# A change to a kernel

A Trainium2 kernel in raw Bass. Each change is traced through the code before it is run; then its result is given, and at the end why.

## The inputs

From the reference program:

~~~python
D_MODEL = 1024
BATCH = 1
SEQ = 256
DEPTH = 2
CTX_LEN = 256
GRID_W = 64
HEAD_DIM = 64
A_Q_HEADS = 6
A_KV_HEADS = 2
F_GROUPS = 4
F_GROUP_CH = 64
C_Q_HEADS = 6
C_KV_HEADS = 2
WINDOW = 128
Q_BLOCK = 128
ROPE_THETA = 10000.0
AXIS_ROT = HEAD_DIM // 2
D_FF = -(-8 * D_MODEL // (3 * 256)) * 256
NORM_EPS = 1e-6
NEG_INF = -1e30
Q_A_W = A_Q_HEADS * HEAD_DIM
KV_A_W = A_KV_HEADS * HEAD_DIM
F_W = F_GROUPS * F_GROUP_CH
Q_C_W = C_Q_HEADS * HEAD_DIM
KV_C_W = C_KV_HEADS * HEAD_DIM
IN_WIDTH = Q_A_W + 2 * KV_A_W + F_W + Q_C_W + 2 * KV_C_W
MIX_WIDTH = Q_A_W + F_W + Q_C_W
RMS_EPS = 1e-6
N_BRANCH = 3
A_HEADS = 6
A_WIDTH = A_HEADS * HEAD_DIM
A_BLOCK = 256
A_TOPK = 3
A_QCHUNK = 32
B_HEADS = 6
B_WIDTH = B_HEADS * HEAD_DIM
B_KV_DIM = HEAD_DIM
B_TOPK = 256
B_IDX_HEADS = 4
B_IDX_DIM = HEAD_DIM
B_QCHUNK = 128
C_GROUPS = ((128, 1), (512, 4), (2048, 16))
C_SLOTS = 4
C_HEADS = C_SLOTS * len(C_GROUPS)
C_WIDTH = C_SLOTS * HEAD_DIM
C_BLOCK = 128
def setup_inputs(seed=0):
    out = dict(first_inputs(seed))
    for name, value in second_inputs(seed + 1).items():
        if name != "x":
            out[name + "_2"] = value
    return out
def setup_inputs(seed=0):
    import zlib
    import numpy as np
    out = dict(_drawn_inputs(seed))
    spreads = {}
    factors = {'b_ada': 2.869,
     'g_mix': 3.531,
     'q_norm': 8.0,
     'k_norm': 8.0,
     'sink': 8.0,
     'norm_g_2': 3.952,
     'final_norm_g_2': 2.824}
    for name, (base, spread) in spreads.items():
        noise = np.random.default_rng([zlib.crc32(name.encode()), seed]).standard_normal(out[name].shape)
        drawn = base * np.exp(spread * noise) if base else spread * noise
        out[name] = jnp.asarray(drawn.astype(out[name].dtype))
    for name, factor in factors.items():
        out[name] = (out[name] * factor).astype(out[name].dtype)
    return out
~~~

## The kernel

This version passes the check below. Parts that the changes do not touch are left out, as marked.

~~~python
from contextlib import ExitStack
import numpy as np
import concourse.bass as bass
from concourse import mybir
ALU = mybir.AluOpType
ACT = mybir.ActivationFunctionType
AX = mybir.AxisListType
F32 = mybir.dt.float32
F32R = mybir.dt.float32r
P = 128
D = 1024
KC = D // P
HD = 64
SEQ = 256
NT = SEQ // P
DEPTH = 2
# ... lines 17 to 22 left out
EPS = 1e-6
SCALE = HD ** -0.5
# ... lines 25 to 32 left out
    def next(self, sem, k=1):
        self.n[id(sem)] = self.n.get(id(sem), 0) + k
        return self.n[id(sem)]
    def now(self, sem):
        return self.n.get(id(sem), 0)
# ... lines 38 to 42 left out
FV_A, FV_F, FV_C = 0, 128, 384
# ... lines 44 to 63 left out
def proj_jobs(blocks, tiles, kv_tiles=()):
# ... lines 65 to 68 left out
            lo = 384 if t in kv_tiles and blk["kind"] == "qk" else 0
            out.append((b, t, lo, w))
    return out
def build_program(nc, a, consts, out):
    ctx = ExitStack()
    with ctx:
# ... lines 75 to 81 left out
        def within(name, of, at, shape, dt=F32):
            return nc.alloc_sbuf_tensor_at(name, shape, dt, offset=where[of] + at)
        def sem(name):
            return ctx.enter_context(nc.semaphore(name))
        where = {}
        resid = sb("resid", [P, 2 * NT, D])
        scr = sb("scr", [P, 2 * NT, D])
        hTh = sb("hTh", [P, KC, 4 * P], F32R)
        hTl = sb("hTl", [P, KC, 4 * P], F32R)
# ... lines 91 to 95 left out
        work = sb("work", [P, 5376])
        ident = sb("ident", [P, P])
        sel = sb("sel", [P, 2 + 2 * P])
# ... lines 99 to 103 left out
        gates = sb("gates", [P, 2, 2, D])
        rows64 = sb("rows64", [64, P])
        brows = sb("brows", [96, P])
        cols = sb("cols", [P, 64])
        csil = sb("csil", [P, KC, 32])
        bcols = sb("bcols", [P, 96])
        mod = sb("mod", [P, DEPTH, 6, KC, 2])
        scl = sb("scl", [P, DEPTH, 2, KC, 2])
        modp = sb("modp", [P, 4, 2])
        qkg = sb("qkg", [P, 2, DEPTH, HD])
        snk = sb("snk", [P, 12])
        snk8 = sb("snk8", [P, 12])
        zero = sb("zero", [P, 1])
        zrow = sb("zrow", [1, 32])
        mhalf = sb("mhalf", [P, 8])
        iw16 = sb("iw16", [P, NT, 4])
        rstd = sb("rstd", [P, 4])
        ss = sb("ss", [P, 4])
# ... lines 122 to 128 left out
        rsin = within("rsin", "scr", 8192, [P, 512])
# ... lines 130 to 139 left out
        score = work[:, 0:2304].rearrange("p (s n) -> p s n", s=3)
        pT = work[:, 2304:5376].rearrange("p (s c q) -> p s c q", s=2, c=6)
        isc = work[:, 0:512].rearrange("p (t n) -> p t n", t=2)
# ... lines 143 to 148 stand in the diff
        masks2 = gates[:, 0, :, :].rearrange("p b (m t n) -> p (b m) t n", m=2, t=NT)
# ... lines 150 to 156 stand in the diff
            return [x[:, n % SPLIT, 0:(UNIT // w) * w].rearrange("p (k w) -> p k w", w=w) for x in (wh, wl)]
        consts_loaded = sem("consts_loaded")
        late_loaded = sem("late_loaded")
        unit_loaded = [sem(f"unit_loaded{i}") for i in range(RING)]
        out_stored = sem("out_stored")
# ... lines 162 to 167 left out
        ada_half = sem("ada_half")
        ada_sum = sem("ada_sum")
# ... lines 170 to 181 stand in the diff
        prod_done = sem("prod_done")
        row_squares = sem("row_squares")
        resid_ready = sem("resid_ready")
# ... lines 185 to 187 left out
        group_done = sem("group_done")
        evac_act = sem("evac_act")
        evac_dve = sem("evac_dve")
# ... lines 191 to 209 left out
        gu_done = sem("gu_done")
        silu_ready = sem("silu_ready")
        actv_ready = sem("actv_ready")
        down_done = sem("down_done")
        ysum_done = sem("ysum_done")
# ... lines 215 to 217 left out
        final_ready = sem("final_ready")
        dve_chain = sem("dve_chain")
        pool_chain = sem("pool_chain")
        act_chain = sem("act_chain")
        X, C = (0, 1), (2, 3)
# ... lines 223 to 228 left out
        def tiles_of(l):
            return X + C if l == 0 else X
# ... lines 231 to 297 left out
        split_of = {}
# ... lines 299 to 316 left out
        for step, l in program:
# ... lines 318 to 329 left out
                tiles = tiles_of(l) if step == "wout1" else X
# ... lines 331 to 349 left out
            if step == "ffn":
# ... lines 351 to 356 left out
                for kind, i in order:
# ... lines 358 to 360 left out
                    else:
                        w = a["w_gate"] if kind == "g" else a["w_up"]
                        plan([(raw3(len(units), 256), kview(w[l], 0, 8, 256 * i, 256 * i + 256))],
                             gu_done, plan_count.next(gu_done, 2))
# ... lines 365 to 384 stand in the diff
                    sp.wait_ge(*units[u - RING][1])
                for dst, src in loads:
                    sp.dma_start(dst, src).then_inc(unit_loaded[u % RING], 16)
# ... lines 388 to 400 left out
            for l in range(DEPTH):
# ... lines 402 to 406 left out
                with sp.Fori(0, 5) as j:
                    for n in range(6):
                        i, kind, v = 1 + n // 3, n % 3, u + n
                        sp.wait_ge(lo_ready, split_of[v - RING] + 1 + 6 * j)
                        if kind == 2:
                            dst, src = raw3(v, 1024), w_down[:, bass.ds(2 * (i - 1) + 4 * j, 2), :]
                        else:
                            dst, src = raw3(v, 256), (w_gate, w_up)[kind][:, :, bass.ds(256 * i + 512 * j, 256)]
                        sp.dma_start(dst, src).then_inc(unit_loaded[v % RING], 16)
                u += 30
            while u < len(units):
                if u == ffn_first[1][0] + 35:
                    sp.wait_ge(gates_free, 1)
                    sp.dma_start(gates[:, 1, 0, :], a["g_final"].partition_broadcast(P)).then_inc(late_loaded, 16)
                    sp.dma_start(gates[:, 1, 1, :], a["final_norm_g_2"].partition_broadcast(P)).then_inc(late_loaded, 16)
# ... lines 422 to 430 stand in the diff
            unit = [0]
            pj = [0]
            freed = {}
            tpn, scn, ovn = [0], [0], [0]
            def bank(b):
                if b in freed:
                    pe.wait_ge(*freed.pop(b))
                return ps[b]
            def arrive(u):
                pe.wait_ge(*loaded(u))
            def have_parts(u):
                pe.wait_ge(lo_ready, split_of[u] + 1)
            def product(o, left, right, first, last):
# ... lines 444 to 450 stand in the diff
                n = ada_n[0]
                o = bank(n % 2)
                gate = b // 2 in (2, 5)
                for k in range(KC):
                    if k % 4 == 0:
                        arrive(unit[0] + k // 4)
                    mm = pe.matmul(o[32 * (k % 4):32 * (k % 4) + 32, :], csil[:, k, :],
                                   raw3(unit[0] + k // 4, 512)[:, k % 4, :],
                                   start=(k < 4), stop=(k > 4), skip_group_check=True)
                    if k % 4 == 3:
                        mm.then_inc(ada_half, 1)
# ... lines 462 to 474 left out
            def ada_spread(b, n, row_value):
# ... lines 476 to 485 left out
                else:
                    for x in range(4):
                        mm = pe.transpose(o[:, P * x:P * x + P], adar[:, n % 2, P * x:P * x + P], ident[:, :])
                    mm.then_inc(ada_spread_done, 1)
                freed[2] = (ada_kept, c.next(ada_kept))
            ada_n = [0]
            def ada(blocks):
                waiting = []
                for blk in blocks:
                    waiting.append(ada_sums(*blk))
                    if len(waiting) == 2:
                        ada_spread(*waiting.pop(0))
                    yield
# ... lines 499 to 515 stand in the diff
                o = bank(b)
                hi, lo = parts(split_of[u], 256)
                for k in range(k0, k1):
                    mm = product(o[:, 0:SEQ], (hi[:, k, P * f:P * f + P], lo[:, k, P * f:P * f + P]), rhs(k),
                                 k == k0, k == k1 - 1)
                mm.then_inc(group_done, 1)
                freed[b] = (free, c.next(free))
            def wide(u, groups, w, free, between=None, ring=WIDE, fresh=False):
                banks = []
                for hf in range(2):
                    have_parts(u + hf)
                    hi, lo = parts(split_of[u + hf], w)
                    for n, (lhs, c0, c1) in enumerate(groups):
# ... lines 529 to 537 stand in the diff
                            mm.then_inc(group_done, 1)
                            freed[banks[n]] = (free, c.next(free))
                    if hf == 0:
# ... lines 541 to 550 stand in the diff
                o = bank(b)
                for n in range(n_chunks):
                    mm = pe.transpose(o[:, P * n:P * n + P], source(n), ident[:, :])
                mm.then_inc(tp_done, 1)
# ... lines 555 to 639 left out
            def ffn(l):
                tiles = tiles_of(l)
                nt = len(tiles)
                n_col = P * nt
                f0 = ffn_first[l][0]
                s0, p0, a0, y0 = c.now(silu_ready), c.now(prod_done), c.now(actv_ready), c.now(ysum_done)
                for b in list(freed):
                    bank(b)
                def gate_up(u, i, j):
                    for kind in range(2):
                        pe.wait_ge(lo_ready, split_of[u + kind] + 1 + 6 * j)
# ... lines 651 to 665 stand in the diff
                    hi, lo = parts(split_of[u], 1024)
                    for n, t in enumerate(tiles):
                        for hf in range(2):
                            x = 2 * n + hf
                            if x >= 4 or i > 0:
                                pe.wait_ge(ysum_done, y0 + 2 * nt * i + x - 3 + 4 * nt * j)
                            for f in range(2):
                                s = i % 2
                                mm = product(ps[4 + x % 4][:, :],
# ... lines 675 to 677 left out
                            mm.then_inc(down_done, 1)
                def two(i, j):
                    for e in range(2):
# ... lines 681 to 687 stand in the diff
                down(f0 + 32, 10, 0)
                unit[0] = f0 + 33
# ... lines 690 to 711 left out
            for step, l in program:
                if step == "ada":
                    pe.wait_ge(csil_ready, 1)
# ... lines 715 to 725 stand in the diff
                    proj(FIRST_BLOCKS, jobs1(l), WIDE)
                if step == "proj2":
                    index_turns[0] = c.now(tp_evac) + 4
# ... lines 729 to 734 stand in the diff
                    for _ in GATE_UNITS:
# ... lines 736 to 738 left out
                if step == "wout1":
                    pe.wait_ge(mix_split, c.now(ov_evac))
                    pe.wait_ge(mixT_ready, c.now(mixT_ready))
                    wout(tiles_of(l), lambda n, t: mixT(n, P * t, P * t + P, False))
                if step == "merge2":
                    pe.wait_ge(mix_split, c.now(ov_evac))
# ... lines 745 to 758 left out
        @block.scalar
# ... lines 760 to 781 stand in the diff
                while n_split[0] < min(n_used[0] + SPLIT, barriers[passed[0]]):
                    w = n_split[0]
                    u, m, _, _ = splits[w]
                    act.wait_ge(*loaded(u))
                    if w >= SPLIT:
                        act.wait_ge(*splits[w - SPLIT][2:])
                    act.activation(wh[:, w % SPLIT, 0:m], raw[:, u % RING, 0:m], ACT.Copy).then_inc(hi_ready, 1)
                    n_split[0] += 1
            def evac_group(dst, src, fn=ACT.Copy, ring=PJ):
                act.wait_ge(group_done, c.next(group_done))
# ... lines 792 to 832 left out
            def attention(heads, ada_steps=None):
                us = [(h, n, u) for h in heads for n, u in enumerate(h["units"])]
                for i in range(len(us) + 2):
# ... lines 836 to 850 left out
                    if i >= 2:
# ... lines 852 to 856 left out
                        for c0 in range(0, len(ch), 4):
                            part = ch[c0:c0 + 4]
                            step_ = part[1] - part[0] if len(part) > 1 else 1
                            dst = pT[:, hn % 2, part[0]:part[-1] + 1:step_, P * n:P * n + P]
# ... lines 861 to 863 left out
            def fourier(l):
                for t0 in ((0, 2) if l == 0 else (0,)):
                    for cc in range(2):
                        act.wait_ge(four_done, c.next(four_done))
                        act.activation(four[:, 0, :], ps[0][:, :], ACT.Copy).then_inc(four_evac, 1)
# ... lines 869 to 879 stand in the diff
                a0 = c.now(actv_ready)
                def lead(u, j):
                    w = split_of[u]
# ... lines 883 to 885 left out
                    act.wait_ge(s, v + (8 if s is gu_done else 4 * nt) * j)
                    act.activation(wh[:, w % SPLIT, :], raw[:, u % RING, :], ACT.Copy).then_inc(hi_ready, 1)
                def silu(i, j):
                    for f in range(2):
                        act.wait_ge(gu_done, g0 + 4 * i + f + 1 + 8 * j)
# ... lines 891 to 905 left out
                c.next(actv_ready, 22)
# ... lines 907 to 922 stand in the diff
                    proj(SECOND_BLOCKS, jobs2, False)
                if step == "att1":
# ... lines 925 to 932 stand in the diff
                if step == "gates2":
# ... lines 934 to 941 left out
                if step == "merge2":
                    pj[0] = 0
                    act.wait_ge(ov_evac, OV1 + 8 * (l + 1))
                    for p in range(4):
# ... lines 946 to 953 left out
                        c.next(group_done, 6)
                        c.next(evac_dve, 6)
                        n_used[0] += 1
# ... lines 957 to 963 stand in the diff
            pj, scn = [0], [0]
            def link(ins):
                ins.then_inc(dve_chain, 1)
                dve.wait_ge(dve_chain, c.next(dve_chain))
            def own(ins, s):
                ins.then_inc(s, 1)
                dve.wait_ge(s, c.next(s))
            n_split, n_used, passed = [0], [0], [1]
            def split_ahead():
                while n_split[0] < min(n_used[0] + SPLIT, barriers[passed[0]]):
                    rest(splits[n_split[0]][0], 0)
                    n_split[0] += 1
            def rest(u, j):
                w = split_of[u]
                m = splits[w][1]
# ... lines 979 to 989 stand in the diff
                dve.wait_ge(ada_sum, c.next(ada_sum))
# ... lines 991 to 995 left out
            def ada_keep(la, b):
                k, hf = b // 2, b % 2
# ... lines 998 to 1003 left out
                link(dve.tensor_reduce(modp[:, :, :], ps[2][:, :].rearrange("p (n q j) -> p n j q", n=4, q=4)[:, :, 0:2, :],
                                       AX.X, ALU.add))
                r = 48 * la + 4 * b
                own(dve.tensor_tensor(mod[:, la, k, 4 * hf:4 * hf + 4, :], modp[:, :, :],
# ... lines 1008 to 1017 stand in the diff
                    ada_take(blk[1])
                    waiting.append(blk)
                    if len(waiting) == 2:
                        ada_keep(*waiting.pop(0))
                    yield
# ... lines 1023 to 1060 stand in the diff
                    blk = blocks[b]
                    c.next(evac_act)
# ... lines 1063 to 1223 left out
            def group_bank(ring):
                dve.wait_ge(group_done, c.next(group_done))
# ... lines 1226 to 1228 left out
            def wout(tiles, gated):
                pj[0] = 0
                for hf in range(2):
                    n_used[0] += 1
                    split_ahead()
                    for t in tiles:
# ... lines 1235 to 1243 stand in the diff
                    split_ahead()
            def ffn(l):
                tiles = tiles_of(l)
                nt = len(tiles)
                f0, g0, d0 = ffn_first[l]
                s0, p0, a0, y0 = c.now(silu_ready), c.now(prod_done), c.now(actv_ready), c.now(ysum_done)
# ... lines 1250 to 1265 left out
                def add_down(i, j):
                    for n, t in enumerate(tiles):
                        for hf in range(2):
                            x = 2 * n + hf
                            dve.wait_ge(down_done, d0 + 2 * nt * i + x + 1 + 4 * nt * j)
                            if i > 0:
                                dve.wait_ge(ysum_done, y0 + 2 * nt * (i - 1) + x + 1 + 4 * nt * j)
                            y = scr[:, t, 512 * hf:512 * hf + 512]
                            dve.tensor_tensor(y, ps[4 + x % 4][:, :], y, ALU.add).then_inc(ysum_done, 1)
                def two(i, j):
                    for e in range(2):
# ... lines 1277 to 1281 left out
                        add_down(i + e - 1, j)
                rest(f0 + 2, 0)
                up(0, 0)
# ... lines 1285 to 1304 stand in the diff
                n = (t + 1) * P
                acc = isc[:, t, 0:n]
# ... lines 1307 to 1322 left out
            def merge(l):
                pj[0] = 0
                for p in range(4):
# ... lines 1326 to 1331 left out
                    for f in range(2):
                        k = 2 * p + f
                        m, x = mval[:, 0, :], mval[:, 1, :]
                        for br in range(3):
                            o = group_bank(WIDE)
                            if f == 0 and br == 0:
                                dve.wait_ge(evac_act, c.now(evac_act))
# ... lines 1339 to 1342 left out
                        link(dve.tensor_copy(mmh[:, k, :], m))
                        own(dve.tensor_tensor(mml[:, k, :], m, mmh[:, k, :].bitcast(F32), ALU.subtract),
                            merged_ready)
# ... lines 1346 to 1372 stand in the diff
                    c.next(group_done, len(jobs1(l)))
                if step == "proj2":
# ... lines 1375 to 1385 left out
                if step == "att2":
                    dve.wait_ge(evac_act, c.now(evac_act))
# ... lines 1388 to 1396 left out
                if step == "final":
# ... lines 1398 to 1404 stand in the diff
            pool.memset(csil[:, :, :], 0.0).then_inc(setup_pool, 1)
            pool.memset(zero[:, :], 0.0).then_inc(setup_pool, 1)
            pool.memset(mhalf[:, :], -0.5).then_inc(setup_pool, 1)
# ... lines 1408 to 1417 stand in the diff
                    blk = blocks[b]
                    c.next(evac_act)
                    if blk["kind"] != "qk":
                        continue
                    s = nq % 2
                    src = rs[:, s, lo:hi]
                    nh = (hi - lo) // HD
                    if blk["norm"]:
                        pool.wait_ge(evac_act, c.now(evac_act))
# ... lines 1427 to 1433 left out
                    if t in X:
                        if blk["norm"]:
                            pool.wait_ge(hnormed, c.next(hnormed))
                        else:
                            pool.wait_ge(evac_act, c.now(evac_act))
# ... lines 1439 to 1446 left out
                    elif blk["norm"]:
                        c.next(hnormed)
# ... lines 1449 to 1463 stand in the diff
                    proj(SECOND_BLOCKS, jobs2, False)
                if step == "gates2":
# ... lines 1466 to 1472 stand in the diff
    sel = np.zeros((P, 2 + 2 * P), f)
    for j in range(2):
        sel[p % 32 == j, j] = 1
# ... lines 1476 to 1508 left out
def kernel(**inputs):
# ... lines 1510 to 1513 left out
    arrays, args, consts = {}, {}, {}
    for name in _INS:
        arr = np.ascontiguousarray(inputs[name])
        arrays[f"in_{name}"] = arr
        args[name] = nc.dram_tensor(f"in_{name}", arr.shape, _mybir.dt.from_np(arr.dtype), kind="ExternalInput").ap()
    for name, arr in tables().items():
        arrays[f"const_{name}"] = arr
        consts[name] = nc.dram_tensor(f"const_{name}", arr.shape, F32, kind="ExternalInput").ap()
# ... lines 1522 to 1525 left out
~~~

## The check

Each version is built for the chip and then run in the instruction-level simulator with its race detector on. The run must end, and the outputs must be finite and agree with the reference within bounds. A version can fail by a data race, a semaphore race, a deadlock, NaN or inf, wrong values, a read of memory that it has not written, or a refusal by the build. The simulator fills memory that was never written with NaN and refuses most reads of bytes that still belong to an earlier tile. The race detector takes semaphore waits and drains, with what follows from them, as order. Queue order serves between TensorE's matmuls and transposes, except in the row-tile case below; on another engine it does not order a compute instruction's write after an earlier compute instruction's read, whatever the distance. It also counts as data races, when nothing orders them, two engines on one PSUM bank and 32-partition quadrant, reads included; two matmuls from different row tiles of one tiling mode into one bank and quadrant; and two Pool instructions in which different Q7 cores both read or both write the same 16 partitions, the cores being counted from each operand's start partition. A wait on an engine's compute instruction covers its earlier compute instructions. Most reads of SBUF or PSUM bytes last written under another tensor's name are refused, padding included.

## Change 1, to the kernel above

~~~diff
--- before.py
+++ after.py
@@ -143,6 +143,7 @@
         itmp = work[:, 512:768]
         bmask = wmask
         hval = work[:, 0:1024].rearrange("p (s n) -> p s n", s=2)
+        wtmp = work[:, 0:512]
         mgate = work[:, 0:3072].rearrange("p (s g n) -> p s g n", s=2, g=6)
         mtmp = work[:, 3072:3328]
         gsil = scr[:, 2:4, :].rearrange("p t (c n) -> p (t c) n", n=SEQ)
@@ -150,7 +151,7 @@
         grow = gates[:, 1, :, :]
         ps = [ctx.enter_context(nc.psum_tensor(f"ps{i}", [P, 512], F32)) for i in range(8)]
         PJ, SC, TP, OV = (0, 1, 2), (3, 4), (5, 6), 7
-        WIDE = (0, 1, 2, 3, 4)
+        WIDE = (4, 0, 1, 2, 3)
         def raw3(u, w):
             return raw[:, u % RING, 0:(UNIT // w) * w].rearrange("p (k w) -> p k w", w=w)
         def parts(n, w):
@@ -170,12 +171,12 @@
         ada_row = sem("ada_row")
         ada_spread_done = sem("ada_spread_done")
         ada_kept = sem("ada_kept")
-        ms_ready = sem("ms_ready")
+        early_loaded = sem("early_loaded")
+        mod_ready = sem("mod_ready")
         rstd_ready = sem("rstd_ready")
         xn_ready = sem("xn_ready")
         xnT_done = sem("xnT_done")
         hT_ready = sem("hT_ready")
-        hval_ready = sem("hval_ready")
         hTh_ready = sem("hTh_ready")
         hi_ready = sem("hi_ready")
         lo_ready = sem("lo_ready")
@@ -365,20 +366,19 @@
         barriers.append(len(splits))
         def loaded(u):
             return unit_loaded[u % RING], sum(16 * len(units[v][0]) for v in range(u % RING, u + 1, RING))
-        N_CONST = len(consts)
         block = ctx.enter_context(nc.Block())
         @block.sync
         def _(sp):
-            def load(dst, src):
-                sp.dma_start(dst, src).then_inc(consts_loaded, 16)
-            load(rows64[0:8, :], a["c"].rearrange("a (k p) -> (a k) p", p=P))
-            load(rows64[8:16, :], a["c_ctx"].rearrange("(k p) -> k p", p=P))
-            load(rows64[16:32, :], a["g_mix"].rearrange("l (k p) -> (l k) p", p=P))
-            load(rows64[32:48, :], a["g_ffn"].rearrange("l (k p) -> (l k) p", p=P))
-            load(rows64[48:64, :], a["norm_g_2"].rearrange("l (k p) -> (l k) p", p=P))
-            load(ident[:, :], consts["ident"])
-            load(sel[:, :], consts["sel"])
-            load(brows[:, :], a["b_ada"].rearrange("l (k p) -> (l k) p", p=P))
+            def load(dst, src, arrived=consts_loaded):
+                sp.dma_start(dst, src).then_inc(arrived, 16)
+            load(rows64[0:8, :], a["c"].rearrange("a (k p) -> (a k) p", p=P), early_loaded)
+            load(rows64[8:16, :], a["c_ctx"].rearrange("(k p) -> k p", p=P), early_loaded)
+            load(rows64[16:32, :], a["g_mix"].rearrange("l (k p) -> (l k) p", p=P), early_loaded)
+            load(rows64[32:48, :], a["g_ffn"].rearrange("l (k p) -> (l k) p", p=P), early_loaded)
+            load(rows64[48:64, :], a["norm_g_2"].rearrange("l (k p) -> (l k) p", p=P), early_loaded)
+            load(ident[:, :], consts["ident"], early_loaded)
+            load(sel[:, :], consts["sel"], early_loaded)
+            load(brows[:, :], a["b_ada"].rearrange("l (k p) -> (l k) p", p=P), early_loaded)
             def load_unit(u):
                 loads, _ = units[u]
                 if u >= RING:
@@ -422,9 +422,10 @@
                     sp.dma_start(gates[:, 0, :, :], consts["masks2"]).then_inc(late_loaded, 16)
                 load_unit(u)
                 u += 1
-            sp.wait_ge(final_ready, 1)
-            sp.dma_start(out[0].rearrange("(t p) d -> p t d", p=P), scr[:, 0:2, :]).then_inc(out_stored, 16)
-            sp.wait_ge(out_stored, 16)
+            for t in X:
+                sp.wait_ge(final_ready, t + 1)
+                sp.dma_start(out[0].rearrange("(t p) d -> p t d", p=P)[:, t, :], scr[:, t, :]).then_inc(out_stored, 16)
+            sp.wait_ge(out_stored, 32)
         @block.tensor
         def _(pe):
             c = Count()
@@ -444,7 +445,7 @@
                 pe.matmul(o, left[0], right[0], start=first, stop=False)
                 pe.matmul(o, left[0], right[1], start=False, stop=False)
                 return pe.matmul(o, left[1], right[0], start=False, stop=last)
-            pe.wait_ge(consts_loaded, 16 * N_CONST_ALL)
+            pe.wait_ge(early_loaded, 16 * N_EARLY)
             pe.transpose(ps[0][:, 0:64], rows64[:, :], ident[0:64, 0:64])
             pe.transpose(ps[0][:, 64:160], brows[:, :], ident[0:96, 0:96]).then_inc(setup_pe, 1)
             def ada_sums(la, b):
@@ -499,17 +500,24 @@
                 while waiting:
                     ada_spread(*waiting.pop(0))
                 yield
-            def norm(tiles, col0):
-                for k in range(KC):
-                    o = bank(k % 3)
-                    if k == 0:
-                        pe.wait_ge(xn_ready, c.next(xn_ready, len(tiles)))
-                    for n, t in enumerate(tiles):
-                        mm = pe.transpose(o[:, P * n:P * n + P], scr[:, t, P * k:P * k + P], ident[:, :])
+            def turn_rows(s, banks):
+                pe.wait_ge(xn_ready, c.next(xn_ready, 2))
+                for kk in range(KC // 2):
+                    b = banks[kk % len(banks)]
+                    o = bank(b)
+                    for x in range(4):
+                        k, t = 2 * kk + x // 2, 2 * s + x % 2
+                        mm = pe.transpose(o[:, P * x:P * x + P], scr[:, t, P * k:P * k + P], ident[:, :])
                     mm.then_inc(xnT_done, 1)
-                    freed[k % 3] = (hval_ready, c.next(hval_ready))
+                    freed[b] = (hT_ready, c.next(hT_ready))
+            def norm(streams, banks):
                 row0[0] = c.now(hT_ready)
-                c.next(hT_ready, KC)
+                turn_rows(0, banks)
+                if streams == 2:
+                    later.append(lambda: turn_rows(1, (5, 6, 7)))
+            def second_stream():
+                if later:
+                    later.pop()()
             def narrow(u, k0, k1, f, rhs, free):
                 b = WIDE[pj[0] % 5]
                 pj[0] += 1
@@ -529,9 +537,11 @@
                         if hf == 0:
                             banks.append(ring[pj[0] % len(ring)])
                             pj[0] += 1
+                            if fresh and n == 2:
+                                second_stream()
                             bank(banks[n])
                         for k in range(4):
-                            rows_at(4 * hf + k, fresh and n == 0)
+                            rows_at(n // 2, 4 * hf + k, fresh and n % 2 == 0)
                             mm = product(ps[banks[n]][:, 0:c1 - c0], lhs(4 * hf + k), (hi[:, k, c0:c1], lo[:, k, c0:c1]),
                                          hf == 0 and k == 0, hf == 1 and k == 3)
                         if hf == 1:
@@ -541,10 +551,10 @@
                         mm.then_inc(half_used, 1)
                         if between:
                             between()
-            row0 = [0]
-            def rows_at(k, first):
+            row0, later = [0], []
+            def rows_at(s, k, first):
                 if first:
-                    pe.wait_ge(hT_ready, row0[0] + k + 1)
+                    pe.wait_ge(hT_ready, row0[0] + 4 * s + k // 2 + 1)
             def turn(n_chunks, source, free=tp_evac):
                 b = TP[tpn[0] % 2]
                 tpn[0] += 1
@@ -651,15 +661,30 @@
                         hi, lo = parts(split_of[u + kind], 256)
                         for f in range(2):
                             b = 2 * kind + f
-                            if i > 0 and kind == 0:
+                            if kind == 0:
                                 pe.wait_ge(silu_ready, s0 + 2 * (i - 1) + f + 1 + 4 * j)
-                            if i > 0 and kind == 1:
+                            if kind == 1:
                                 pe.wait_ge(prod_done, p0 + 2 * (i - 1) + f + 1 + 4 * j)
                             for k in range(KC):
-                                rows_at(k, i == 0 and b == 0)
                                 mm = product(ps[b][:, 0:n_col], (hi[:, k, P * f:P * f + P], lo[:, k, P * f:P * f + P]),
                                              (hTh[:, k, 0:n_col], hTl[:, k, 0:n_col]), k == 0, k == KC - 1)
                             mm.then_inc(gu_done, 1)
+                def first_gate_up():
+                    for s in range(nt // 2):
+                        for kind in range(2):
+                            have_parts(f0 + kind)
+                            hi, lo = parts(split_of[f0 + kind], 256)
+                            for f in range(2):
+                                at = slice(SEQ * s, SEQ * s + SEQ)
+                                for k in range(KC):
+                                    rows_at(s, k, kind == 0 and f == 0)
+                                    mm = product(ps[2 * kind + f][:, at],
+                                                 (hi[:, k, P * f:P * f + P], lo[:, k, P * f:P * f + P]),
+                                                 (hTh[:, k, at], hTl[:, k, at]), k == 0, k == KC - 1)
+                                if s == nt // 2 - 1:
+                                    mm.then_inc(gu_done, 1)
+                            if s == 0 and kind == 0:
+                                second_stream()
                 def down(u, i, j):
                     pe.wait_ge(lo_ready, split_of[u] + 1 + 6 * j)
                     pe.wait_ge(actv_ready, a0 + 2 * (i + 1) + 4 * j)
@@ -681,7 +706,7 @@
                         u = f0 + 2 + 3 * (i + e - 1)
                         gate_up(u, i + e, j)
                         down(u + 2, i + e - 1, j)
-                gate_up(f0, 0, 0)
+                first_gate_up()
                 two(1, 0)
                 with pe.Fori(0, 4) as j:
                     two(3, j)
@@ -715,11 +740,11 @@
                     for _ in ada(ADA_HEAD):
                         pass
                 if step == "norm1":
-                    norm(X + C, 0)
+                    norm(2, (0, 1, 2, 3) if l else (5, 6, 7))
                 if step == "norm1b":
-                    norm(tiles_of(l), 0)
+                    norm(len(tiles_of(l)) // 2, (5, 6, 7))
                 if step == "norm2":
-                    norm(X, 0)
+                    norm(1, (5, 6, 7))
                 if step == "final":
                     c.next(xn_ready, 2)
                 if step == "proj1":
@@ -729,6 +754,8 @@
                     proj(SECOND_BLOCKS, jobs2, PJ)
                 if step == "att1":
                     attention(heads_first(l), ada(ADA_BESIDE[l]))
+                    if l == 0:
+                        pe.wait_ge(consts_loaded, 16 * N_LATER)
                     fourier(l)
                 if step == "gates2":
                     pj[0] = 0
@@ -760,22 +787,18 @@
         def _(act):
             c = Count()
             pj, tpn, ovn = [0], [0], [0]
-            act.wait_ge(consts_loaded, 16 * N_CONST_ALL)
             act.wait_ge(cols_ready, 1)
             act.wait_ge(setup_pool, 5)
             act.activation(csil[:, :, 0:2].rearrange("p k j -> p j k"),
                            cols[:, 0:16].rearrange("p (j k) -> p j k", j=2), ACT.Silu).then_inc(csil_ready, 1)
-            def square_rows(tiles):
-                act.wait_ge(evac_dve, c.now(evac_dve))
-                act.wait_ge(resid_ready, c.now(resid_ready))
-                for n, t in enumerate(tiles):
-                    if t % 2:
-                        act.activation(scr[:, t, :], resid[:, t, :], ACT.Square, accum_out=ss[:, n:n + 1])\
-                            .then_inc(row_squares, 1)
-            def scale_rows(tiles):
-                act.wait_ge(rstd_ready, c.next(rstd_ready))
-                for n, t in enumerate(tiles):
-                    act.activation(scr[:, t, :], resid[:, t, :], ACT.Copy, scale=rstd[:, n:n + 1])\
+            rows_from = {t: (consts_loaded, 16 * N_LATER) for t in X + C}
+            def norm_rows(tiles):
+                for t in tiles:
+                    act.wait_ge(*rows_from[t])
+                    act.activation(scr[:, t, :], resid[:, t, :], ACT.Square, accum_out=ss[:, t:t + 1])\
+                        .then_inc(row_squares, 1)
+                    act.wait_ge(rstd_ready, c.next(rstd_ready))
+                    act.activation(scr[:, t, :], resid[:, t, :], ACT.Copy, scale=rstd[:, t:t + 1])\
                         .then_inc(xn_ready, 1)
             n_split, n_used, passed = [0], [0], [1]
             def split_ahead():
@@ -869,11 +892,26 @@
                         act.wait_ge(four_done, c.next(four_done))
                         act.activation(hTh[:, 3 + cc, P * t0:P * t0 + SEQ], ps[1][:, 0:SEQ], ACT.Copy)\
                             .then_inc(four_lead, 1)
-            def lead_rows(tiles):
-                n = P * len(tiles)
-                for k in range(KC):
-                    act.wait_ge(hval_ready, c.next(hval_ready))
-                    act.activation(hTh[:, k, 0:n], hval[:, k % 2, 0:n], ACT.Copy).then_inc(hTh_ready, 1)
+            def norm(streams, which, l, banks):
+                for s in range(streams):
+                    norm_rows((2 * s, 2 * s + 1))
+                    if s == 0:
+                        split_ahead()
+                        if which < 2:
+                            act.wait_ge(mod_ready, 2 * l + which + 1)
+                    for kk in range(KC // 2):
+                        act.wait_ge(xnT_done, c.next(xnT_done))
+                        b = (banks if s == 0 else (5, 6, 7))
+                        o = ps[b[kk % len(b)]]
+                        for x in range(2):
+                            k = 2 * kk + x
+                            h, i = hTh[:, k, SEQ * s:SEQ * s + SEQ], o[:, SEQ * x:SEQ * x + SEQ]
+                            if which == 2:
+                                ins = act.activation(h, i, ACT.Copy, scale=cols[:, 48 + 8 * l + k:49 + 8 * l + k])
+                            else:
+                                ins = act.activation(h, i, ACT.Identity, bias=mod[:, l, 3 * which, k, s:s + 1],
+                                                     scale=scl[:, l, which, k, s:s + 1])
+                            ins.then_inc(hTh_ready, 1)
             def ffn(l):
                 nt = len(tiles_of(l))
                 f0, g0, _ = ffn_first[l]
@@ -907,16 +945,17 @@
                 n_split[0] += 31
                 n_used[0] += 33
             for step, l in program:
-                if step in ("norm1", "norm1b", "norm2"):
-                    tiles = X + C if step == "norm1" else tiles_of(l) if step == "norm1b" else X
-                    square_rows(tiles)
-                    split_ahead()
-                    scale_rows(tiles)
-                    lead_rows(tiles)
+                if step == "norm1":
+                    norm(2, 0, l, (0, 1, 2, 3) if l else (5, 6, 7))
+                if step == "norm1b":
+                    norm(len(tiles_of(l)) // 2, 1, l, (5, 6, 7))
+                if step == "norm2":
+                    norm(1, 2, l, (5, 6, 7))
                 if step == "final":
-                    square_rows(X)
-                    scale_rows(X)
-                    c.next(resid_ready, 1 if l == 0 else 0)
+                    norm_rows(X)
+                    if l == 0:
+                        for t in X:
+                            rows_from[t] = (resid_ready, c.next(resid_ready))
                 if step == "proj1":
                     proj(FIRST_BLOCKS, jobs1(l), True)
                 if step == "proj2":
@@ -925,8 +964,11 @@
                     attention(heads_first(l), 2 * (len(ADA_BESIDE[l]) + 1))
                     fourier(l)
                 if step in ("wout1", "wout2"):
-                    c.next(evac_dve, 2 * len(tiles_of(l) if step == "wout1" else X))
-                    c.next(group_done, 2 * len(tiles_of(l) if step == "wout1" else X))
+                    tiles = tiles_of(l) if step == "wout1" else X
+                    c.next(evac_dve, len(tiles))
+                    for t in tiles:
+                        rows_from[t] = (evac_dve, c.next(evac_dve))
+                    c.next(group_done, 2 * len(tiles))
                     for _ in range(4):
                         n_used[0] += 1
                         split_ahead()
@@ -957,7 +999,8 @@
                         split_ahead()
                 if step == "ffn":
                     ffn(l)
-                    c.next(resid_ready)
+                    for t in tiles_of(l):
+                        rows_from[t] = (resid_ready, c.next(resid_ready))
         @block.vector
         def _(dve):
             c = Count()
@@ -979,11 +1022,9 @@
                 dve.wait_ge(hi_ready, w + 1 + 6 * j)
                 dve.tensor_tensor(wl[:, w % SPLIT, 0:m], raw[:, u % RING, 0:m], wh[:, w % SPLIT, 0:m].bitcast(F32),
                                   ALU.subtract).then_inc(lo_ready, 1)
-            dve.wait_ge(consts_loaded, 16 * N_CONST_ALL)
             dve.wait_ge(setup_pe, 1)
             link(dve.tensor_copy(bcols[:, :], ps[0][:, 64:160]))
             own(dve.tensor_copy(cols[:, :], ps[0][:, 0:64]), cols_ready)
-            link(dve.tensor_scalar(snk8[:, :], snk[:, :], 1.0 / SCALE, None, ALU.mult))
             ada_n, spread_at = [0], []
             def ada_take(b):
                 n = ada_n[0]
@@ -1008,10 +1049,10 @@
                                       bcols[:, r:r + 4].unsqueeze(2).broadcast_to([P, 4, 2]), ALU.add), ada_kept)
                 if b in (3, 9):
                     n, g0 = b // 6, (16, 32)[b // 6]
-                    link(dve.scalar_tensor_tensor(
+                    own(dve.scalar_tensor_tensor(
                         out=scl[:, la, n, :, :], in0=mod[:, la, k, :, :], scalar=1.0,
                         in1=cols[:, g0 + 8 * la:g0 + 8 * la + 8].unsqueeze(2).broadcast_to([P, KC, 2]),
-                        op0=ALU.add, op1=ALU.mult))
+                        op0=ALU.add, op1=ALU.mult), mod_ready)
             def ada(blocks):
                 waiting = []
                 for blk in blocks:
@@ -1023,38 +1064,33 @@
                 while waiting:
                     ada_keep(*waiting.pop(0))
                 yield
-            def row_norm(tiles):
-                for n, t in enumerate(tiles):
-                    if t % 2 == 0:
-                        link(dve.tensor_tensor_reduce(scr[:, t, :], resid[:, t, :], resid[:, t, :], 1.0, 0.0,
-                                                      ALU.mult, ALU.add, ss[:, n:n + 1]))
-                dve.wait_ge(row_squares, c.next(row_squares, len(tiles) // 2))
-                own(dve.tensor_scalar(ss[:, 0:len(tiles)], ss[:, 0:len(tiles)], 1.0 / D, EPS, ALU.mult, ALU.add),
-                    ms_ready)
-            def norm(tiles, which, l):
-                row_norm(tiles)
+            def norm(streams, which, l, banks):
                 split_ahead()
-                n = P * len(tiles)
-                def tail(k):
-                    dve.wait_ge(hTh_ready, c.next(hTh_ready))
-                    own(dve.tensor_tensor(hTl[:, k, 0:n], hval[:, k % 2, 0:n], hTh[:, k, 0:n].bitcast(F32),
-                                          ALU.subtract), hT_ready)
-                for k in range(KC):
-                    dve.wait_ge(xnT_done, c.next(xnT_done))
-                    for s in range(len(tiles) // 2):
-                        o, i = hval[:, k % 2, SEQ * s:SEQ * s + SEQ], ps[k % 3][:, SEQ * s:SEQ * s + SEQ]
-                        if which == 2:
-                            ins = dve.tensor_scalar(o, i, cols[:, 48 + 8 * l + k:49 + 8 * l + k], None, ALU.mult)
-                        else:
-                            ins = dve.tensor_scalar(o, i, scl[:, l, which, k, s:s + 1], mod[:, l, 3 * which, k, s:s + 1],
-                                                    ALU.mult, ALU.add)
-                        if s < len(tiles) // 2 - 1:
-                            link(ins)
-                        else:
-                            own(ins, hval_ready)
-                    if k:
-                        tail(k - 1)
-                tail(KC - 1)
+                def tail(s, kk, written):
+                    dve.wait_ge(dve_chain, written)
+                    at = slice(SEQ * s, SEQ * s + SEQ)
+                    own(dve.tensor_tensor(hTl[:, 2 * kk:2 * kk + 2, at],
+                                          hval[:, kk % 2, :].rearrange("p (k n) -> p k n", k=2),
+                                          hTh[:, 2 * kk:2 * kk + 2, at].bitcast(F32), ALU.subtract), hT_ready)
+                for s in range(streams):
+                    waiting = None
+                    for kk in range(KC // 2):
+                        dve.wait_ge(hTh_ready, c.next(hTh_ready, 2))
+                        b = (banks if s == 0 else (5, 6, 7))
+                        p_ = ps[b[kk % len(b)]]
+                        for x in range(2):
+                            k = 2 * kk + x
+                            o, i = hval[:, kk % 2, SEQ * x:SEQ * x + SEQ], p_[:, SEQ * x:SEQ * x + SEQ]
+                            if which == 2:
+                                ins = dve.tensor_scalar(o, i, cols[:, 48 + 8 * l + k:49 + 8 * l + k], None, ALU.mult)
+                            else:
+                                ins = dve.tensor_scalar(o, i, scl[:, l, which, k, s:s + 1],
+                                                        mod[:, l, 3 * which, k, s:s + 1], ALU.mult, ALU.add)
+                            ins.then_inc(dve_chain, 1)
+                        if waiting:
+                            tail(*waiting)
+                        waiting = (s, kk, c.next(dve_chain, 2))
+                    tail(*waiting)
             def proj(blocks, jobs, first, l):
                 nq = 0
                 for b, t, lo, hi in jobs:
@@ -1235,9 +1271,9 @@
                         o = group_bank(WIDE)
                         r = resid[:, t, 512 * hf:512 * hf + 512]
                         if gated:
-                            link(dve.tensor_tensor(rsin[:, :], o[:, :], gates[:, t // 2, 0, 512 * hf:512 * hf + 512],
+                            link(dve.tensor_tensor(wtmp, o[:, :], gates[:, t // 2, 0, 512 * hf:512 * hf + 512],
                                                    ALU.mult))
-                            own(dve.tensor_tensor(r, r, rsin[:, :], ALU.add), evac_dve)
+                            own(dve.tensor_tensor(r, r, wtmp, ALU.add), evac_dve)
                         else:
                             own(dve.tensor_tensor(r, o[:, :], r, ALU.add), evac_dve)
                     n_used[0] += 1
@@ -1285,20 +1321,22 @@
                 two(1, 0)
                 with dve.Fori(0, 4) as j:
                     two(3, j)
-                add_down(10, 0)
+                for n, t in enumerate(tiles):
+                    for hf in range(2):
+                        x = 2 * n + hf
+                        dve.wait_ge(down_done, d0 + 20 * nt + x + 1)
+                        dve.wait_ge(ysum_done, y0 + 20 * nt + x)
+                        y = scr[:, t, 512 * hf:512 * hf + 512]
+                        dve.tensor_tensor(y, ps[4 + x % 4][:, :], y, ALU.add).then_inc(ysum_done, 1)
+                    dve.wait_ge(ysum_done, y0 + 20 * nt + 2 * n + 2)
+                    link(dve.tensor_tensor(scr[:, t, :], scr[:, t, :], gates[:, t // 2, 1, :], ALU.mult))
+                    own(dve.tensor_tensor(resid[:, t, :], resid[:, t, :], scr[:, t, :], ALU.add), resid_ready)
                 n_split[0] += 31
                 n_used[0] += 33
                 c.next(silu_ready, 22)
                 c.next(prod_done, 22)
                 c.next(actv_ready, 22)
-                dve.wait_ge(ysum_done, c.next(ysum_done, 22 * nt))
-                for t in tiles:
-                    link(dve.tensor_tensor(scr[:, t, :], scr[:, t, :], gates[:, t // 2, 1, :], ALU.mult))
-                    ins = dve.tensor_tensor(resid[:, t, :], resid[:, t, :], scr[:, t, :], ALU.add)
-                    if t == tiles[-1]:
-                        own(ins, resid_ready)
-                    else:
-                        link(ins)
+                c.next(ysum_done, 22 * nt)
                 if l == DEPTH - 1:
                     dve.sem_inc(gates_free, 1)
             def index_part(t, h0):
@@ -1346,27 +1384,25 @@
                     n_used[0] += 1
                     split_ahead()
             def final(n):
-                row_norm(X)
-                dve.wait_ge(xn_ready, c.now(xn_ready) + 2)
                 for t in X:
-                    ins = dve.tensor_tensor((resid if n == 0 else scr)[:, t, :], scr[:, t, :], grow[:, n, :],
-                                            ALU.mult)
-                    if t == 0:
-                        link(ins)
-                    else:
-                        own(ins, final_ready if n else resid_ready)
+                    dve.wait_ge(xn_ready, c.next(xn_ready))
+                    own(dve.tensor_tensor((resid if n == 0 else scr)[:, t, :], scr[:, t, :], grow[:, n, :],
+                                          ALU.mult), final_ready if n else resid_ready)
             for step, l in program:
                 if step == "ada":
                     for _ in ada(ADA_HEAD):
                         pass
                 if step == "norm1":
-                    norm(X + C, 0, l)
+                    norm(2, 0, l, (0, 1, 2, 3) if l else (5, 6, 7))
                     c.next(xn_ready, 4)
+                    if l == 0:
+                        dve.wait_ge(consts_loaded, 16 * N_LATER)
+                        link(dve.tensor_scalar(snk8[:, :], snk[:, :], 1.0 / SCALE, None, ALU.mult))
                 if step == "norm1b":
-                    norm(tiles_of(l), 1, l)
+                    norm(len(tiles_of(l)) // 2, 1, l, (5, 6, 7))
                     c.next(xn_ready, len(tiles_of(l)))
                 if step == "norm2":
-                    norm(X, 2, l)
+                    norm(1, 2, l, (5, 6, 7))
                     c.next(xn_ready, 2)
                 if step == "proj1":
                     proj(FIRST_BLOCKS, jobs1(l), True, l)
@@ -1398,7 +1434,6 @@
                     if l == 0:
                         dve.wait_ge(late_loaded, 48)
                     final(l)
-                    c.next(xn_ready, 2)
         @block.gpsimd
         def _(pool):
             c = Count()
@@ -1408,10 +1443,14 @@
             pool.memset(pen[:, :, :], 0.0).then_inc(setup_pool, 1)
             pool.memset(zrow[:, :], 0.0).then_inc(setup_pool, 1)
             pool.wait_ge(setup_pool, 5)
-            pool.wait_ge(consts_loaded, 16 * N_CONST_ALL)
-            def inv_sqrt(n):
-                pool.wait_ge(ms_ready, c.next(ms_ready))
-                pool.tensor_tensor(rstd[:, 0:n], ss[:, 0:n], mhalf[:, 0:n], ALU.pow).then_inc(rstd_ready, 1)
+            def inv_sqrt(tiles):
+                for t in tiles:
+                    pool.wait_ge(row_squares, c.next(row_squares))
+                    pool.tensor_scalar(ss[:, t:t + 1], ss[:, t:t + 1], 1.0 / D, EPS, ALU.mult, ALU.add)\
+                        .then_inc(pool_chain, 1)
+                    pool.wait_ge(pool_chain, c.next(pool_chain))
+                    pool.tensor_tensor(rstd[:, t:t + 1], ss[:, t:t + 1], mhalf[:, 0:1], ALU.pow)\
+                        .then_inc(rstd_ready, 1)
             def proj(blocks, jobs, first):
                 nq = 0
                 for b, t, lo, hi in jobs:
@@ -1449,15 +1488,20 @@
                     nq += 1
                     nr[0] += 1
             nr = [0]
+            rows = [0]
             for step, l in program:
                 if step == "norm1":
-                    inv_sqrt(4)
+                    inv_sqrt(X + C)
+                    rows[0] += 8
+                    if l == 0:
+                        pool.wait_ge(consts_loaded, 16 * N_LATER)
                 if step == "norm1b":
-                    inv_sqrt(len(tiles_of(l)))
-                    pool.wait_ge(hT_ready, 8 * (2 * l + 2))
+                    inv_sqrt(tiles_of(l))
+                    rows[0] += 2 * len(tiles_of(l))
+                    pool.wait_ge(hT_ready, rows[0])
                     pool.memset(scr[:, 0:len(tiles_of(l)), :], 0.0).then_inc(yzero, 1)
                 if step in ("norm2", "final"):
-                    inv_sqrt(2)
+                    inv_sqrt(X)
                 if step == "proj1":
                     proj(FIRST_BLOCKS, jobs1(l), True)
                 if step == "proj2":
@@ -1466,7 +1510,8 @@
                     c.next(evac_act, 8)
                 if step == "merge2":
                     c.next(evac_act, 24)
-N_CONST_ALL = 18
+N_EARLY = 8
+N_LATER = 10
 def tables():
     f = np.float32
     p = np.arange(P)
~~~

### Trace

1. Hunks in order.
   - `wtmp` is added on `work[:, 0:512]`, and WIDE is rotated to (4,0,1,2,3).
   - Semaphores: `ms_ready` and `hval_ready` go, `early_loaded` and `mod_ready` come.
   - Eight loads move to `early_loaded`. The output is stored per tile.
   - PE: `turn_rows` per stream with four transposes per bank, a deferred `second_stream`, `rows_at(s,k,..)` and `first_gate_up`.
   - Act: `norm_rows` per tile, `rows_from`, and hTh written straight from PSUM.
   - DVE: `mod_ready`, a new `norm`, `wout` through `wtmp`, an `ffn` tail that finishes each tile, and a per-tile `final`.
   - Pool: `inv_sqrt` per tile, `rows` totals. Constants: N_EARLY=8, N_LATER=10.

2. Constants. Eight loads carry `early_loaded`, and 8+10=18 equals the old N_CONST_ALL. The remaining `load` calls are left out and take the default semaphore. PE waits for 128 before reading rows64, brows, ident and sel. DVE reads ps[0] after `setup_pe`, and Act reads `cols` after `cols_ready`. Act waits for `consts_loaded` 160 before reading resid, and everything after `xn_ready` inherits that. Pool and DVE wait before proj1. The old code waited for all 18 at the start, so issuing these loads cannot depend on later progress. Closed.

3. Row statistics. For tile t, Act writes scr[t] and ss[t] and increments `row_squares`. Pool waits, rewrites ss[t], waits on `pool_chain`, then writes rstd[t] from `mhalf[:, 0:1]`, which it set itself. Act waits for `rstd_ready` before overwriting scr[t]. The next rewrite of rstd[t] waits for a square issued after Act's reading copy. All operands are SBUF, legal for Pool.

4. Does `rows_from` name the right values? FFN l=0 gives resid_ready 1..4, FFN l=1 gives 5 and 6, and the first final gives 7 and 8, which matches the DVE `own` calls. For wout, `c.next(evac_dve, len)` skips hf=0 and then one is taken per tile in hf=1, 2*len in all. resid[t] is complete at that value.

5. Could Act overwrite scr while wout still uses it? The temporary formerly at scr byte 8192 is tile 2's row, but the changed lines use `wtmp`. Its write is linked, and its read is followed by `own`, so the next trip's write is ordered. Attention's PE reads of score precede the `group_done` that DVE awaits. The next user of those bytes, hval, is on DVE too.

6. hTh against wout1 and gate_up readers: Act writes hTh only after `xnT_done`, from transposes issued after those matmuls. The Trainium skill's TensorE page says MATMULs complete in program order. The deferred stream writes columns 256:512 while groups 0 and 1 read 0:256. Disjoint.

7. Norm banks with (5,6,7): kk=0,1,2,3 use 5,6,7,5. PE needs hT_ready of kk=0 before kk=3. DVE issues tail(0) after computing kk=1, which needs only bank 6. No cycle. Act reads a bank twice and increments `hTh_ready` by 2. DVE waits for both before reading the same bank, so they never meet there. The PSUM page makes even two readers on one bank and quadrant an error; here Act may be at kk+1, a different bank.

8. hval: kk=0 writes slot 0, kk=1 writes slot 1 and tail(0) waits for `dve_chain` 2 above the base, then `own` waits for hT_ready. kk=2 rewrites slot 0 only after that, and kk=3 likewise after tail(1). The last tail finishes before stream 1. The extra chain increments in flight come later on the same FIFO engine, so they cannot stand in for the earlier ones. Shapes are [P,2,256] on both inputs and output.

9. Row counts: each stream gives 4. Pool's totals are 8 and 16 for l=0, then 24 and 28 for l=1. `rows_at(1,7)` gives row0+8. In `wide`, n=0 waits for row0+1..2 in hf=0, n=2 issues the second stream and waits for row0+5..6, and hf=1 reaches row0+8. Whether proj1's first block has four groups at l=1 is in omitted lines; `jobs1` and the kv-tile path suggest it, and no printed line contradicts it.

10. Norm1 at l=1 begins while DVE finishes tiles 2 and 3 from ps[4..7]. Its stream 0 uses 0..3, whose FFN readers are finished. Stream 1 uses 5..7 only after xn_ready of tiles 2 and 3, hence after their resid_ready. The first wide bank, 4, follows hT_ready from DVE, which is after the FFN tail.

11. `first_gate_up`: `bank(b)` clears all freed entries first. For nt=4, s=0 fills columns 0:256 of banks 0..3 and s=1 fills 256:512. Does its start=True damage s=0? The PSUM page says only bits are cleared, and the s=0 groups are finished. gu_done rises by 4 in the old order. Down into 5..7 has no `bank` wait of its own, but s=1 waits for row0+8, after all normalisation reads. At nt=2, the initial freed waits cover them. Later gate_up calls have i>=1.

12. Could the second stream deadlock on weights? kind=0 needs part f0. Act splits before its stream 0 and DVE at the start of norm; `n_split += 31` against 33 units shows that two are ready before ffn. No need for DVE to leave norm first.

13. FFN tail, nt=4: x waits for down_done d0+80+x+1 and ysum y0+80+x. PE for x=4 needs y0+81, given by x=0. After x=1, DVE waits for y0+82, multiplies scr[0] and updates resid[0]. x=7 ends at y0+88 = 22*nt. Sound.

14. `mod_ready` follows scl by `own`, with mod already retained. Value 1 precedes norm1 l=0; later values are also covered by evac_dve or resid_ready. Identity with scale and bias matches the DVE affine; hTl takes up the hTh rounding difference.

15. WIDE is used by name in the printed producers and consumers. Final: DVE waits per xn_ready and increments final_ready twice; Sync stores each tile and waits for the full 32.

16. Weighing: no fault found. The riskiest access is the down write into banks 5..7 after the deferred transposes, closed by `rows_at(s, k, kind == 0 and f == 0)` at s=1, k=7. What is left is omitted lines on blocks and scratch places. The forecast is a pass.

Verdict before the run: it passes the check (chance of passing: 80 in 100).

### Result

The version passed the check.

## Why change 1 passed

A near version failed with a data race:

~~~text
PsumBankConflict: PSUM bank conflict (core 0): DVE READ(ps5) and the earlier Activation READ(ps5) both use PSUM bank 5, partitions 0-31, and nothing orders them: the earlier instruction is Activation instruction #9 and engine DVE is only synchronized with Activation instructions through #7.
Prior Instruction I-8768 : ACT Activation out=[dt.float32r@hTh_51_set+512:[[4096, 128], [1, 256]]] in=[dt.float32@ps5_set+256:[[512, 128], [1, 256]], dt.float32@mod_72_set+2:[[192, 128], [1, 1]], dt.float32@scl_73_set+2:[[64, 128], [1, 1]], 0] func=ActivationFunctionType.Identity  update:S[hTh_ready]++1
[cut]
~~~

From that version to this one:

~~~diff
--- before.py
+++ after.py
@@ -1069,5 +1069,4 @@
                 def tail(s, kk, written):
                     dve.wait_ge(dve_chain, written)
-                    dve.wait_ge(hTh_ready, c.next(hTh_ready, 2))
                     at = slice(SEQ * s, SEQ * s + SEQ)
                     own(dve.tensor_tensor(hTl[:, 2 * kk:2 * kk + 2, at],
@@ -1077,5 +1076,5 @@
                     waiting = None
                     for kk in range(KC // 2):
-                        dve.wait_ge(xnT_done, c.next(xnT_done))
+                        dve.wait_ge(hTh_ready, c.next(hTh_ready, 2))
                         b = (banks if s == 0 else (5, 6, 7))
                         p_ = ps[b[kk % len(b)]]
~~~

The easiest place to break was the new sharing of a PSUM bank between Activation and DVE. The change lets `act.activation(h, i, ...)` read the transposed rows straight from PSUM to form `hTh`, while DVE reads the same bank to form `hval`. The deciding rule is the check's, and the PSUM page states it too: two engines on one bank and 32-partition quadrant must be ordered, two reads included.

In the passing version DVE executes `dve.wait_ge(hTh_ready, c.next(hTh_ready, 2))` before it reads `p_`. Activation increments `hTh_ready` once for each of its two reads, so both are finished. PE refills the bank only after `hT_ready`, which DVE gives in `tail`, so Activation cannot return to it early.

The near version waited only for `xnT_done` before the read, which frees both engines together, and put the `hTh_ready` wait in `tail`. The message names that pair: DVE READ(ps5) against Activation #9 reading `ps5_set+256`, with DVE synchronized only through #7. The offsets `+256`, `mod_72_set+2` and `hTh_51_set+512` fit x=1, k=1 of stream 0 in the first `norm1`. `tail` still gets its `hTh` values, since its pair's wait now comes earlier.

The trace in hindsight. The forecast was right. Step 7 decided it: `hTh_ready` counts both Activation reads, DVE waits for both, and a read beside a read still counts as a conflict. Its cycle test also holds: with banks 5, 6, 7, 5, tail(0) comes after the reads of kk=1 and before kk=3 is needed. Step 9 left the group count of the first block at l=1 to omitted lines, and step 16 left omitted lines on blocks and scratch places open. The simulator pass settles both for this check, and also the `down` write into banks 5 to 7 that step 11 closed. None of this was run on a chip.

To carry over. When a change lets a second engine read a PSUM bank directly, check that one engine waits for every read by the other before its own first read, because a common wait on the producer does not order two readers.
